# A change to a kernel

A Trainium2 kernel in raw Bass. Each change is traced through the code before it is run; then its result is given, and at the end why.

## The inputs

From the reference program:

~~~python
D_MODEL = 1024
BATCH = 1
SEQ = 512
DEPTH = 1
CHUNK = 64
POOL_WIDTH = 1024
POOL_WINDOWS = (2, 4, 8, 16)
POOL_GROUPS = len(POOL_WINDOWS)
POOL_GROUP_WIDTH = POOL_WIDTH // POOL_GROUPS
HGRN_WIDTH = 1024
HGRN_EXPAND = 128
HGRN_HEADS = HGRN_WIDTH // HGRN_EXPAND
HGRN_HEAD_V = HGRN_WIDTH // HGRN_HEADS
MIX_WIDTH = POOL_WIDTH + HGRN_WIDTH
IN_WIDTH = 2 * POOL_WIDTH + 4 * HGRN_WIDTH
EPS = 1e-6
N_BRANCH = 4
BRANCH_WIDTH = 512
Q_BLOCK = 128
GM_GROUPS = 4
GM_CHUNK = 128
GM_GROUP_DIM = BRANCH_WIDTH // GM_GROUPS
DSA_HEADS = 4
DSA_HEAD_DIM = BRANCH_WIDTH // DSA_HEADS
DSA_LATENT = 128
IDX_HEADS = 4
IDX_DIM = 64
TOPK_MAX = 256
CONV_WIDTH = 3
FOX_HEADS = 4
FOX_HEAD_DIM = BRANCH_WIDTH // FOX_HEADS
W = BRANCH_WIDTH
IN_SPLITS = (
    W, W, W,
    W, DSA_LATENT, IDX_HEADS * IDX_DIM, IDX_DIM, IDX_HEADS, W,
    W, W, W, W,
    W, W, W, FOX_HEADS, W,
    N_BRANCH * D_MODEL,
)
IN_WIDTH_2 = sum(IN_SPLITS)
_drawn_inputs = setup_inputs
def setup_inputs(seed=0):
    out = dict(first_inputs(seed))
    for name, value in second_inputs(seed + 1).items():
        if name != "x":
            out[name + "_2"] = value
    return out
def setup_inputs(seed=0):
    import zlib
    import numpy as np
    out = dict(_drawn_inputs(seed))
    spreads = {}
    factors = {'ada_b': 4.162,
     'pool_scale': 5.148,
     'hgrn_norm_w': 4.024,
     'norm_post_w': 3.37,
     'gm_ln_g_2': 21.889,
     'gm_ln_b_2': 51.127,
     'gm_b_s_2': 10.353,
     'dsa_kv_g_2': 8.0,
     'fox_b_f_2': 29.96}
    for name, (base, spread) in spreads.items():
        noise = np.random.default_rng([zlib.crc32(name.encode()), seed]).standard_normal(out[name].shape)
        drawn = base * np.exp(spread * noise) if base else spread * noise
        out[name] = __import__('jax').numpy.asarray(drawn.astype(out[name].dtype))
    for name, factor in factors.items():
        out[name] = (out[name] * factor).astype(out[name].dtype)
    return out
~~~

## The kernel

This version passes the check below. Parts that the changes do not touch are left out, as marked.

~~~python
import numpy as np
import concourse.bass as bass
from concourse import mybir
from contextlib import ExitStack
P = 128
S = 512
TT = S // P
D = 1024
KT = D // P
HEADS = 8
C = 64
NC = S // C
EPS = 1e-6
U = 1024
RING = 5
# ... lines 16 to 24 left out
ORDER = [u for u in FETCH if u[0] == "fk"]
# ... lines 26 to 32 left out
for kind in ("bs", "bq", "av", "au", "az"):
# ... lines 34 to 36 left out
for kind in ("dq", "dk", "dv", "bz", "dz"):
# ... lines 38 to 40 left out
ORDER += [("w2", j) for j in range(8)]
ADA = ("ada", "gate_ada")
FETCH += ORDER[KT:]
UNIT = {u: n for n, u in enumerate(ORDER)}
USED = [u for u in ORDER if u[0] not in ADA]
STEP = {u: k for k, u in enumerate(USED)}
ADA_RING = 8
# ... lines 48 to 50 left out
WIDTH = {"fk": 7 * P, "pw": 512, "bs": 2 * SIDE}
TOKEN_UNITS = {"i": 4, "wo": 8, "bs": 4, "av": 4, "dv": 4, "w2": 4}
# ... lines 53 to 60 left out
BY_DVE = ("gp", "gh", "pw", "az", "bz", "cz", "dz", "cx", "cb", "br", "w2")
GATE_ORDER = [u for u in USED if u[0] in GATES]
RESULT = {}
FREED = []
_freed = {"act": 0, "dve": 0}
for _kind, _j in USED:
    _per = TOKEN_UNITS.get(_kind, 1)
    if _j % _per:
        continue
    RESULT[_kind, _j // _per] = len(FREED)
    if _kind == "fk" and _j:
        continue
# ... lines 73 to 82 left out
HALVES = [0, 1, 2, 4, 8, 16, 32, 64]
NL = len(HALVES)
_first = STEP["q", 4]
LEVEL_AT = {USED[_first + n]: m for m, n in enumerate([*range(0, 16, 2), 20, 22, 24, 26, 28, 29, 30, 31])}
WIDEN_AT = {USED[STEP[u] + 1]: m for u, m in LEVEL_AT.items()}
assert len(LEVEL_AT) == len(WIDEN_AT) == 2 * NL and STEP["q", 7] < _first + 20 and USED[_first + 33] == ("gh", 0)
B = 32
NS = NL - 2
LEVEL_BANKS = {}
# ... lines 92 to 99 left out
HEAD_AT = {u: n for n, u in enumerate([("gh", j) for j in range(8)] + [("wo", 0), ("wo", 1)])}
# ... lines 101 to 113 left out
TOPK_STEPS = [3, 3, 3, 0, 2, 2, 1, 1, 1, 1, 1, 1] + 15 * [2]
# ... lines 115 to 119 left out
TOGETHER = {("wo", 15): 4, ("bs", 2): 3, ("w2", 7): 2}
# ... lines 121 to 123 left out
def topk_rounds(slot):
    if slot not in range(len(TOPK_STEPS)):
        return []
    first = sum(TOPK_STEPS[:slot])
    return [(1 + i // ROUNDS, i % ROUNDS) for i in range(first, min(first + TOPK_STEPS[slot], 3 * ROUNDS))]
# ... lines 129 to 133 left out
for _name, _n in (("c", 8), ("ada_b", 16), ("pre_w", 8), ("pool_scale", 8), ("lb", 8), ("nw", 1),
                  ("conv_w", 12)):
    PAR[_name] = slice(_at, _at + _n)
    _at += _n
NPAR = _at
def program(nc, dram, out):
    f32, f32r, bf16, i32 = mybir.dt.float32, mybir.dt.float32r, mybir.dt.bfloat16, mybir.dt.int32
    ALU, ACT, AX = mybir.AluOpType, mybir.ActivationFunctionType, mybir.AxisListType
    with ExitStack() as ctx:
# ... lines 143 to 162 left out
        gate_post = at("gate_post", R_GP, [P, D])
# ... lines 164 to 178 left out
        def cols(n):
# ... lines 180 to 182 left out
        ss_h, rstd_h, ss_kv, rstd_kv, ss_o, rstd_o = (cols(n) for n in (4, 4, 4, 4, 8, 8))
        top_max, top_neg, row_sum, row_inv = cols(32), cols(32), cols(32), cols(32)
        bn, bn_mean, rstd_v, cum_q, idx_w, top8, bf_col, pick_f, forget_tok = (
            cols(n) for n in (24, 8, 4, 16, 16, 8, 1, 8, 16))
        x_in = at("x_in", R_V, [P, TT, D])
        ada_raw = [at("ada_raw0", R_K, [P, ADA_RING // 2, U]), at("ada_raw1", R_B, [P, ADA_RING // 2, U])]
        turn_x = at("turn_x", R_H, [P, TT, P])
        squares = at("squares", R_G, [P, D])
# ... lines 191 to 194 left out
        junk = at("junk", R_X, [P, D])
# ... lines 196 to 204 left out
        values = at("values", R_V, [P, TT, D])
# ... lines 206 to 224 left out
        x_again = at("x_again", R_V, [P, TT, D])
        x2_at = at("x2", R_B, [P, TT, D])
        x2 = [x2_at[:, t, :] for t in range(TT)]
        gate_row = at("gate_row", R_HT + 16384, [P, D])
        post_row = at("post_row", R_HT + 20480, [P, D])
        kv_row = at("kv_row", R_H + 8192, [P, P])
        norm_row = at("norm_row", R_H, [P, D])
        x2_normed = at("x2_normed", R_K, [P, TT, D])
        left_squares, y_squares = at("left_squares", R_X, [P, TT, S]), at("y_squares", R_X + 4096, [P, S])
        first_hi, first_lo = at("first_hi", R_G, [P, U], f32r), at("first_lo", R_G + 4096, [P, U], f32r)
        x2_squares = at("x2_squares", R_H + 4096, [P, D])
# ... lines 236 to 274 left out
        final_row = at("final_row", R_K, [P, D])
        assert M + 33024 <= nc.sbuf_usable_end, (M, nc.sbuf_usable_end)
        acc = [ctx.enter_context(nc.psum_tensor(f"acc{n}", [P, S], f32)) for n in range(4)]
        side = [ctx.enter_context(nc.psum_tensor(f"side{n}", [P, S], f32)) for n in range(4)]
        def sem(name):
            return ctx.enter_context(nc.semaphore(name))
# ... lines 281 to 287 left out
        unit_used = sem("unit_used")
        freed = {"act": sem("freed_act"), "dve": sem("freed_dve")}
# ... lines 290 to 310 left out
        mixp_hi_made, mixp_made = sem("mixp_hi_made"), sem("mixp_made")
        gate_summed = sem("gate_summed")
        y_squared, y_bias_made, y_rstd, x2_made = sem("y_squared"), sem("y_bias_made"), sem("y_rstd"), sem("x2_made")
        left_squared = sem("left_squared")
        tiles_made, f_heads_made = sem("tiles_made"), sem("f_heads_made")
        x2_rstd, x2_norm_made, x2T_made, h2_hi_made, h2_made = (
            sem(n) for n in ("x2_rstd", "x2_norm_made", "x2T_made", "h2_hi_made", "h2_made"))
        small_rows, up_here, spatial_here, masked = sem("small_rows"), sem("up_here"), sem("spatial_here"), sem("masked")
        lat_rstd, lat_made, idxT_made, idxT_copied = sem("lat_rstd"), sem("lat_made"), sem("idxT_made"), sem("idxT_copied")
        dots_made, relu_made, cut_made = sem("dots_made"), sem("relu_made"), sem("cut_made")
        relu_used, sel_made = sem("relu_used"), sem("sel_made")
        latq_made, latq_copied = sem("latq_made"), sem("latq_copied")
        logits_made, max_made, exp_made, probs_made = sem("logits_made"), sem("max_made"), sem("exp_made"), sem("probs_made")
        turned, bank2_read, summed, bank3_read = (
            sem(n) for n in ("turned", "bank2_read", "summed", "bank3_read"))
        bn_made, bn_rstd, v_made, mixed_made, mixed_read = (
            sem(n) for n in ("bn_made", "bn_rstd", "v_made", "mixed_made", "mixed_read"))
        y_final, y_hi_made, y_made = sem("y_final"), sem("y_hi_made"), sem("y_made")
        fgt_made, fgt_abs, fgt_ln, fgt_sum, fgt_hi, fgt_ready = (
# ... lines 330 to 335 stand in the diff
            by, n = FREED[result]
            eng.wait_ge(freed[by], n)
        def wait_read(eng, use):
            copies, n = banks_read(use)
            eng.wait_ge(level_copied if copies == "level" else outer_copied, n)
        def wait_tile(eng, end, t):
            if t < TT - 1:
                eng.wait_ge(tiles_made, (TT - 1) * GROUP_ENDS.index(end) + t + 1)
            else:
                eng.wait_ge(unit_used, STEP[end] + 1)
        def split_at(k):
            if USED[k] == ("bs", 0):
                return first_hi[:, :], first_lo[:, :]
            return w_hi[:, k % SPLITS, :], w_lo[:, k % SPLITS, :]
        def ada_tile(j):
            return ada_raw[j % ADA_RING // 4][:, j % 4, :]
        def gate_e(n):
            return silu_e[:, :] if n < 16 else silu_e2[:, :]
        def level_view(tile, half):
            return tile.rearrange("p (n w) -> p n w", w=2 * half)
        block = ctx.enter_context(nc.Block())
        @block.sync
        def _(sp):
            for kind, j in FETCH:
                if kind == "x":
                    sp.dma_start(x_in[:, j, :], dram["x"][j * P:(j + 1) * P, :]).then_inc(x_here[j], 16)
                    continue
                if kind == "ada":
                    last = j - ADA_RING
                    if last >= 0:
                        sp.wait_ge(ada_summed, ada_count("ada", last))
                        if last == 3:
                            sp.wait_ge(mod_summed, 2)
                    sp.dma_start(ada_tile(j), dram["ada"][j, :, :]).then_inc(ada_in[j % ADA_RING], 16)
                    continue
                n = UNIT[kind, j]
                if n >= RING:
                    last = ORDER[n - RING]
                    if last[0] == "gate_ada":
                        sp.wait_ge(ada_summed, ada_count(*last))
                    else:
                        sp.wait_ge(lo_made, STEP[last] + 1)
                if kind == "gate_ada":
                    src = dram["ada_w"][j * P:(j + 1) * P, 2 * D:3 * D]
                else:
                    src = dram[kind][j if kind != "wo" else j // 8 * 8 + wo_pair(j), :, :]
                width = WIDTH.get(kind, U)
                sp.dma_start(raw[:, n % RING, 0:width], src).then_inc(raw_in[n % RING], 16)
            out_tiles = out.rearrange("(t p) d -> p t d", p=P)
            for t in range(TT):
                sp.wait_ge(left_made, t + 1)
                sp.wait_ge(out_made, t + 1)
                sp.dma_start(out_tiles[:, t, :], x2[t]).then_inc(stored, 16)
            sp.wait_ge(stored, 16 * TT)
        @block.gpsimd
        def _(pool):
# ... lines 392 to 417 left out
            def window_sums(g):
# ... lines 419 to 422 left out
                for r in range(g + 1):
                    dst, shift = sums[r % 2], 1 << r
                    reach += shift
                    ins = nc.gpsimd.tensor_tensor(out=dst[:, :, reach:], in0=src[:, :, reach:],
                                                  in1=src[:, :, reach - shift:16 + S - shift], op=ALU.add)
# ... lines 428 to 439 left out
            pool.wait_ge(unit_used, STEP["gh", 7] + 1)
# ... lines 441 to 447 left out
            for o, name in enumerate(("w_uk", "w_uv")):
# ... lines 449 to 462 left out
            pool.wait_ge(unit_used, STEP["br", 2 * KT - 1] + 1)
            pool.dma_start(final_row[:, :], dram["final_g"].partition_broadcast(P)).then_inc(final_here, 16)
        @block.scalar
        def _(act):
# ... lines 467 to 471 left out
            def split_hi(k):
                kind, j = USED[k]
                n, width = UNIT[kind, j], WIDTH.get(kind, U)
                act.wait_ge(raw_in[n % RING], 16 * (n // RING + 1))
                if k >= SPLITS and (kind, j) != ("bs", 0):
                    act.wait_ge(unit_used, k - SPLITS + 1)
                nc.scalar.activation(split_at(k)[0][:, 0:width], raw[:, n % RING, 0:width], ACT.Copy)\
# ... lines 479 to 486 left out
            def rstd_of_x(t):
                then(nc.scalar.activation(rstd[:, t:t + 1], ss[:, t:t + 1], ACT.Ln, scale=1.0 / D, bias=EPS))
# ... lines 489 to 498 left out
            def copy_xT(kt):
                act.wait_ge(xT_made, kt) if kt < 7 else act.wait_ge(x7_made, 1)
                nc.scalar.activation(hT_full[:, kt, :], (acc + side)[kt][:, :], ACT.Copy).then_inc(xT_copied, 1)
# ... lines 502 to 518 left out
            def copy_out(dst, result, by, **more):
                nc.scalar.activation(dst, acc[result % 4][:, :], ACT.Copy, **more).then_inc(by, 1)
            def enter_second_block():
                def square_y(t):
                    wait_tile(act, ("wo", 15), t)
                    nc.scalar.activation(y_squares[:, :], acc[(RESULT["wo", 1] + t) % 4][:, :], ACT.Square,
                                         accum_out=ss_y[:, 4 + t:5 + t]).then_inc(y_squared, 1)
                def rstd_of_y(t):
                    act.wait_ge(y_squared, t + 1)
                    then(nc.scalar.activation(rstd_y[:, t:t + 1], ss_y[:, 4 + t:5 + t], ACT.Ln, scale=1.0 / D,
                                              bias=ss_y[:, 8 + t:9 + t]))
                    nc.scalar.activation(rstd_y[:, t:t + 1], rstd_y[:, t:t + 1], ACT.Exp, scale=-0.5).then_inc(y_rstd, 1)
                def rstd_of_x2(t):
                    act.wait_ge(x2_made, t + 1)
                    then(nc.scalar.activation(x2_squares[:, :], x2[t], ACT.Square, accum_out=ss_h[:, t:t + 1]))
                    then(nc.scalar.activation(rstd_h[:, t:t + 1], ss_h[:, t:t + 1], ACT.Ln, scale=1.0 / D, bias=EPS))
                    nc.scalar.activation(rstd_h[:, t:t + 1], rstd_h[:, t:t + 1], ACT.Exp, scale=-0.5).then_inc(x2_rstd, 1)
                def upper_h2(t):
                    for n in (2 * t, 2 * t + 1):
                        act.wait_ge(x2T_made, n + 1)
                        half = n % 2
                        nc.scalar.activation(hT_hi[:, 4 * half:4 * half + 4, t * P:(t + 1) * P],
# ... lines 541 to 562 left out
            def side_slot(slot):
# ... lines 564 to 569 left out
                for s in SUM_AT.get(slot, []):
                    if s % 4 == 3:
# ... lines 572 to 577 left out
                        else:
                            tok = slice((q % TT) * P, (q % TT + 1) * P)
                            nc.scalar.activation(y_raw["d"][:, :, tok], side[3][:, :].rearrange("p (h s) -> p h s", s=P),
# ... lines 581 to 623 left out
            def copy_outer(m):
                act.wait_ge(scores_made, m + 1)
                pair, l = m // NL, m % NL
                if l == NS:
                    ps = side[LEVEL_BANKS[m][0] % 4]
                    for b in (0, 2):
                        ins = nc.scalar.activation(blocks(attn[pair], b, b + 1),
                                                   ps[b * B:(b + 1) * B, :].rearrange("p (n s) -> p n s", s=B), ACT.Copy)
                    ins.then_inc(outer_copied, 1)
                else:
                    for i, use in enumerate(LEVEL_BANKS[m]):
# ... lines 635 to 640 left out
            for k, (kind, j) in enumerate(USED):
# ... lines 642 to 653 left out
                if g is not None:
                    act.wait_ge(d_made, g + 1)
                    if g:
                        act.wait_ge(unit_used, STEP["pw", g - 1] + 1)
# ... lines 658 to 672 left out
                if (kind, j) not in EARLIER and (kind, j) not in GROUP_ENDS and k >= KT:
                    act.wait_ge(unit_used, k + 1)
                if (kind, j) == ("fk", KT - 1):
                    for h in range(HEADS - 1):
                        if h < HEADS - 2:
                            act.wait_ge(f_heads_made, h + 1)
                        else:
                            act.wait_ge(unit_used, k + 1)
                        nc.scalar.activation(forget_g[:, h, :], (acc + side)[h][:, :], ACT.Exp, scale=-1.0)\
                            .then_inc(freed["act"] if h < 4 else side_f_read, 1)
                if kind == "f":
                    nc.scalar.activation(forget_g[:, j, :], acc[RESULT[kind, j] % 4][:, :], ACT.Exp, scale=-1.0)\
                        .then_inc(freed["act"], 1)
                if kind == "q":
                    nc.scalar.activation(queries[:, j, :], acc[RESULT[kind, j] % 4][:, :], ACT.Copy)\
                        .then_inc(freed["act"], 1)
                if kind == "u":
                    if j >= 2:
                        act.wait_ge(d_lo_made, j // 2)
                    nc.scalar.activation(u_pad[:, j % 2, 16:], acc[RESULT[kind, j] % 4][:, :], ACT.Copy)\
                        .then_inc(freed["act"], 1)
# ... lines 694 to 701 left out
                if (kind, j % 4) == ("i", 3):
                    act.wait_ge(d_lo_made, 4)
                    for t in range(TT):
                        r = RESULT["i", j // 4] + t
                        wait_tile(act, (kind, j), t)
                        nc.scalar.activation(values[:, t, (j // 4) * S:(j // 4 + 1) * S], acc[r % 4][:, :], ACT.Copy)\
                            .then_inc(freed["act"], 1)
# ... lines 709 to 714 left out
                if (kind, j) == ("wo", 7):
                    for t in range(TT):
                        r = RESULT["wo", 0] + t
                        wait_tile(act, (kind, j), t)
                        nc.scalar.activation(y_left[:, t, :], acc[r % 4][:, :], ACT.Copy).then_inc(freed["act"], 1)
# ... lines 720 to 726 left out
                if (kind, j) == ("bs", 3):
                    for t in range(TT):
                        wait_tile(act, (kind, j), t)
                        nc.scalar.activation(side_tok[:, t, :], acc[(RESULT["bs", 0] + t) % 4][:, 0:SIDE], ACT.Copy)\
                            .then_inc(freed["act"], 1)
# ... lines 732 to 792 left out
                if kind == "ga":
                    if j >= 2:
                        wait_freed(act, RESULT["br", (j - 2) // 2] + j % 2)
                    nc.scalar.activation(sig[:, j % 2, :], acc[r % 4][:, :], ACT.Sigmoid).then_inc(freed["act"], 1)
# ... lines 797 to 801 left out
                if (kind, j) == ("w2", 3):
                    for t in range(TT):
                        wait_freed(act, RESULT["w2", 0] + t)
                        nc.scalar.activation(h_squares[:, t, :], x2[t][:, 0:S], ACT.Square, accum_out=ss_o[:, t:t + 1])\
                            .then_inc(h_sq, 1)
                if (kind, j) == ("w2", 7):
                    act.wait_ge(left_scaled, 1)
                    for t in range(TT):
                        wait_freed(act, RESULT["w2", 1] + t)
# ... lines 811 to 820 left out
        def _(dve):
# ... lines 822 to 826 left out
            def add_ada(kind, j):
# ... lines 828 to 834 left out
                else:
                    nc.vector.scalar_tensor_tensor(out=gate_post[:, :], in0=raw[:, n % RING, :], scalar=silu_c[:, j:j + 1],
                                                   in1=gate_post[:, :], op0=ALU.mult, op1=ALU.add).then_inc(ada_summed, 1)
# ... lines 838 to 878 left out
            def split_lo(k):
                kind, j = USED[k]
                n, width = UNIT[kind, j], WIDTH.get(kind, U)
# ... lines 882 to 888 left out
                hi, lo = split_at(k)
                nc.vector.tensor_tensor(out=lo[:, 0:width], in0=raw[:, n % RING, 0:width],
                                        in1=hi[:, 0:width].bitcast(f32), op=ALU.subtract).then_inc(lo_made, 1)
# ... lines 892 to 908 left out
            def widen_products(m):
# ... lines 910 to 918 left out
                half = HALVES[l]
# ... lines 920 to 925 left out
            def copy_level(m):
                pair, l = m // NL, m % NL
                half, ps, dst = HALVES[l], side[LEVEL_BANKS[m][0] % 4], near[pair]
# ... lines 929 to 941 left out
            def bound_gate(n):
                dve.wait_ge(silu_exp, n + 1)
                nc.vector.tensor_scalar(gate_e(n), gate_e(n), 1.0, 1.0e19, ALU.add, ALU.min).then_inc(silu_bound, 1)
            def finish_gate(n, result, dst):
                dve.wait_ge(silu_sig, n + 1)
                ins = nc.vector.tensor_tensor(out=dst, in0=acc[result % 4][:, :], in1=gate_e(n), op=ALU.mult)
                ins.then_inc(freed["dve"], 1)
# ... lines 949 to 996 left out
            def enter_second_block():
                def make_x2(t):
# ... lines 999 to 1003 left out
                    nc.vector.tensor_tensor(out=x2[t][:, S:D], in0=x2[t][:, S:D], in1=x_again[:, t, S:D], op=ALU.add)\
                        .then_inc(freed["dve"], 1)
                    nc.vector.scalar_tensor_tensor(out=x2[t][:, 0:S], in0=y_left[:, t, :], scalar=rstd_y[:, t:t + 1],
                                                   in1=x_again[:, t, 0:S], op0=ALU.mult, op1=ALU.add).then_inc(x2_made, 1)
# ... lines 1008 to 1013 left out
                def lower_h2(t):
                    for n in (2 * t, 2 * t + 1):
                        dve.wait_ge(h2_hi_made, n + 1)
                        half = n % 2
# ... lines 1018 to 1066 left out
            def make_constants():
# ... lines 1068 to 1075 left out
                for l, half in list(enumerate(HALVES))[1:NS]:
                    then(nc.vector.tensor_scalar(junk[:, 0:B], later[:, :], float(half), None, ALU.is_ge))
                    then(nc.vector.scalar_tensor_tensor(out=level_mask[:, l, :], in0=later[:, :], scalar=float(2 * half),
# ... lines 1079 to 1085 left out
                then(nc.vector.tensor_scalar(one_low, low_b, -1.0, 1.0, ALU.mult, ALU.add))
# ... lines 1087 to 1091 left out
            then(nc.vector.tensor_scalar(tmp8, tmp8, 1.0, None, ALU.add))
# ... lines 1093 to 1096 left out
            nc.vector.tensor_tensor_reduce(out=squares[:, :], in0=x_in[:, 1, :], in1=x_in[:, 1, :], scale=1.0, scalar=0.0,
                                           op0=ALU.mult, op1=ALU.add, accum_out=ss[:, 1:2]).then_inc(x_squared, 1)
# ... lines 1099 to 1103 left out
            nc.vector.tensor_scalar(hT_full[:, 0, :], acc[0][:, :], scale_a[:, 0:1], mod[:, 0:1], ALU.mult, ALU.add)                .then_inc(h_full, 1)
# ... lines 1105 to 1112 left out
            for k, (kind, j) in enumerate(USED):
# ... lines 1114 to 1131 left out
                if before[0] in ("az", "bz", "cz"):
# ... lines 1133 to 1135 left out
                    dve.wait_ge(freed["dve"], FREED[RESULT[before]][1])
# ... lines 1137 to 1164 left out
                for h in GATES_AT.get((kind, j), []):
                    dve.wait_ge(f_sig, h + 1)
                    then(nc.vector.tensor_scalar(forget_g[:, h, :], forget_g[:, h, :], one_low[:, h:h + 1],
                                                 low_b[:, h:h + 1], ALU.mult, ALU.add))
                    nc.vector.tensor_scalar(keys[:, h, :], forget_g[:, h, :], -1.0, 1.0, ALU.mult, ALU.add)\
# ... lines 1170 to 1176 left out
                for h in range(HEADS - 1) if (kind, j) == ("fk", KT - 1) else [7] if kind == "f" else []:
# ... lines 1178 to 1181 left out
                    nc.vector.tensor_scalar(forget_g[:, h, :], forget_g[:, h, :], 1.0, 1.0e19, ALU.add, ALU.min)\
# ... lines 1183 to 1190 left out
                if kind == "pw":
                    dve.wait_ge(unit_used, k + 1)
                    wait_freed(dve, RESULT["gp", 2 * j + 1])
                    for o in range(2):
                        r = RESULT["pw", j] + o
                        nc.vector.scalar_tensor_tensor(out=mix_pool[:, 2 * j + o, :], in0=acc[r % 4][:, :],
                                                       scalar=par[:, PAR["pool_scale"]][:, 2 * j + o:2 * j + o + 1],
                                                       in1=silu_out[:, o, :], op0=ALU.mult, op1=ALU.mult)\
                            .then_inc(freed["dve"], 1)
# ... lines 1200 to 1204 left out
                if (kind, j) == ("wo", 10):
                    dve.wait_ge(gate_summed, 2)
                    dve.wait_ge(rows_here, 32)
                    for o in range(2):
                        half = slice(o * S, (o + 1) * S)
                        then(nc.vector.tensor_tensor(out=gate_row[:, half], in0=side[1 + o][:, :], in1=gate_row[:, half],
                                                     op=ALU.add))
                        then(nc.vector.tensor_tensor(out=gate_post[:, half], in0=gate_row[:, half], in1=post_row[:, half],
                                                     op=ALU.mult))
                    dve.wait_ge(left_squared, TT)
                    nc.vector.tensor_scalar(ss_y[:, 8:12], ss_y[:, 0:4], 1.0 / D, EPS, ALU.mult, ALU.add)\
# ... lines 1216 to 1235 left out
                if kind == "bq" and j:
                    w = (j + 1) * P
                    for h in range(4):
# ... lines 1239 to 1246 left out
                        else:
                            ins = nc.vector.scalar_tensor_tensor(out=sc, in0=relu[:, n % 2, 0:w], scalar=weight, in1=sc,
                                                                 op0=ALU.mult, op1=ALU.add)
# ... lines 1250 to 1260 left out
                if kind == "au" and j < 2:
                    for t in (2 * j, 2 * j + 1):
# ... lines 1263 to 1265 left out
                        nc.vector.scalar_tensor_tensor(out=v_norm[:, t, :], in0=v_norm[:, t, :],
                                                       scalar=rstd_v[:, t:t + 1], in1=ln_rows[:, 1, :],
                                                       op0=ALU.mult, op1=ALU.add).then_inc(v_made, 1)
                if kind == "cx":
                    wait_freed(dve, RESULT["cc", j])
                    dve.wait_ge(unit_used, k + 1)
                    if j == 0:
                        then(nc.vector.memset(conv_in[:, 0:2], 0.0))
                    nc.vector.tensor_tensor(out=conv_in[:, 2:], in0=acc[r % 4][:, :], in1=c_gate[:, :], op=ALU.mult)\
                        .then_inc(freed["dve"], 1)
# ... lines 1276 to 1278 left out
                    for tap in (1, 2):
                        then(nc.vector.scalar_tensor_tensor(out=conv[:, :], in0=conv_in[:, tap:tap + S],
                                                            scalar=taps[:, 4 * tap + j:4 * tap + j + 1], in1=conv[:, :],
                                                            op0=ALU.mult, op1=ALU.add))
                if kind == "cb":
                    dve.wait_ge(unit_used, k + 1)
                    nc.vector.tensor_tensor(out=y_raw["c"][:, j, :], in0=acc[r % 4][:, :], in1=conv[:, :], op=ALU.mult)\
                        .then_inc(freed["dve"], 1)
                if (kind, j) == ("dv", 3):
                    for t in (2, 3):
                        wait_tile(dve, (kind, j), t)
                        nc.vector.tensor_copy(fox_v[:, t, :], acc[(RESULT["dv", 0] + t) % 4][:, :])\
                            .then_inc(freed["dve"], 1)
                slot = k - SLOT0
                side_slot(slot)
                if slot in MIXED_AT:
# ... lines 1295 to 1297 left out
                    nc.vector.tensor_tensor(out=mixed[:, :].rearrange("p (c t) -> p c t", t=P),
                                            in0=side[g % 2][:, :].rearrange("p (c t) -> p c t", t=P),
                                            in1=mix_b[:, g, :].unsqueeze(1).broadcast_to([P, TT, P]), op=ALU.add)\
# ... lines 1301 to 1303 left out
                if slot == FORGET_AT:
                    dve.wait_ge(fgt_made, 1)
                    then(nc.vector.memset(forget_r[:, :].bitcast(f32), 0.0))
                    then(nc.vector.tensor_scalar(forget[:, 0, :], side[0][0:4, :], bf_col[0:4, :], None, ALU.add))
# ... lines 1308 to 1316 left out
                    nc.vector.tensor_tensor_scan(out=forget[:, 0, :], data0=forget[:, 1, :], data1=forget[:, 0, :],
                                                 initial=0.0, op0=ALU.mult, op1=ALU.add).then_inc(fgt_sum, 1)
                    dve.wait_ge(fgt_sum, 1)
                    dve.wait_ge(fgt_hi, 1)
                    then(nc.vector.tensor_tensor(out=forget[:, 1, :], in0=forget[:, 0, :],
                                                 in1=forget_r[0:4, :].bitcast(f32), op=ALU.add))
# ... lines 1323 to 1328 left out
                if kind == "br":
                    dve.wait_ge(unit_used, k + 1)
                    for o in range(2):
                        g = 2 * j + o
                        wait_freed(dve, RESULT["ga", g])
                        first = g % 4 == 0
                        if first and j >= 2:
                            dve.wait_ge(m_made, j // 2)
                        dst = merged[:, :] if first else merged_part[:, :]
                        nc.vector.tensor_tensor(out=dst, in0=acc[(r + o) % 4][:, :], in1=sig[:, g % 2, :], op=ALU.mult)\
                            .then_inc(freed["dve"], 1)
                        wait_freed(dve, r + o)
                        if not first:
                            ins = nc.vector.tensor_tensor(out=merged[:, :], in0=merged[:, :], in1=merged_part[:, :],
                                                          op=ALU.add)
# ... lines 1344 to 1352 left out
                if (kind, j) == ("w2", 3):
                    for t in range(TT):
                        r = RESULT["w2", 0] + t
                        wait_tile(dve, (kind, j), t)
                        nc.vector.tensor_tensor(out=x2[t][:, 0:S], in0=acc[r % 4][:, :], in1=x2[t][:, 0:S],
                                                op=ALU.add).then_inc(freed["dve"], 1)
                if (kind, j) == ("w2", 4):
                    dve.wait_ge(h_sq, 4)
                    dve.wait_ge(final_here, 16)
                    nc.vector.tensor_scalar(rstd_o[:, 4:8], ss_o[:, 0:4], 1.0 / D, EPS, ALU.mult, ALU.add)
                    for t in range(TT):
                        wait_freed(dve, RESULT["w2", 0] + t)
                        ins = nc.vector.tensor_tensor(out=x2[t][:, 0:S], in0=x2[t][:, 0:S], in1=final_row[:, 0:S],
                                                      op=ALU.mult)
                    ins.then_inc(left_scaled, 1)
                if (kind, j) == ("w2", 7):
                    def finish_right(t):
                        dve.wait_ge(h_rstd, t + 1)
                        nc.vector.scalar_tensor_tensor(out=x2[t][:, S:D], in0=x2[t][:, S:D], scalar=rstd_o[:, t:t + 1],
                                                       in1=final_row[:, S:D], op0=ALU.mult, op1=ALU.mult)\
# ... lines 1373 to 1381 stand in the diff
        @block.tensor
        def _(pe):
            def weights(k, first=True):
                if first:
                    pe.wait_ge(lo_made, k + 1)
                return split_at(k)
            def bank(result):
                if result >= 4:
                    wait_freed(pe, result - 4)
                return acc[result % 4]
            def product(ps, w, x, first, last):
                nc.tensor.matmul(ps, w[0], x[0], start=first, stop=False)
                nc.tensor.matmul(ps, w[0], x[1], start=False, stop=False)
                return nc.tensor.matmul(ps, w[1], x[0], start=False, stop=last)
            def panel(k, kind, j, early=None, midway=None):
                hi, lo = weights(k)
                ps = bank(RESULT[kind, j])
                for kt in range(KT):
                    if kt == 2 and early is not None:
                        early()
                    if kt == KT // 2 and midway is not None:
                        midway()
                    cols = slice(kt * P, (kt + 1) * P)
                    ins = product(ps[:, :], (hi[:, cols], lo[:, cols]), (hT_hi[:, kt, :], hT_lo[:, kt, :]),
                                  kt == 0, kt == KT - 1)
                ins.then_inc(unit_used, 1)
            def token_units(k, kind, j, source, width, x_ready=None, tile_done=None, early=None):
                per, count = TOKEN_UNITS[kind], TOGETHER.get((kind, j), 1)
                for t in range(TT):
                    r = RESULT[kind, j // per] + t
# ... lines 1412 to 1417 stand in the diff
                        ps = bank(r) if first else acc[r % 4]
                        for a in range(2):
                            x = source(2 * ((j - i) % per) + a)
                            cols = slice(a * width, (a + 1) * width)
                            if early is not None and (t, a) == (1, 0):
                                early()
                            ins = product(ps[:, 0:width], (x[0][:, tok], x[1][:, tok]), (hi[:, cols], lo[:, cols]),
                                          first and a == 0, last and a == 1)
                        if t == TT - 1:
                            ins.then_inc(unit_used, 1)
                    if (kind, j) in GROUP_ENDS and t < TT - 1:
                        ins.then_inc(tiles_made, 1)
                    if tile_done is not None:
                        tile_done(t)
            def level_scores(m):
                pair, l = m // NL, m % NL
                half = HALVES[l]
                if l == 0:
                    wait_freed(pe, RESULT["q", 4 * pair + 3])
# ... lines 1437 to 1444 left out
                for h in range(4):
                    k, q = keys[:, 4 * pair + h, :], queries[:, 4 * pair + h, :]
                    if half == C:
                        ps = side[LEVEL_BANKS[m][h // 2] % 4]
                        for t in range(TT):
                            n0 = (h % 2 * TT + t) * C
                            ins = nc.tensor.matmul(ps[0:C, n0:n0 + C], k[:, t * P:t * P + C], q[:, t * P + C:(t + 1) * P],
                                                   start=True, stop=True)
                        continue
                    ps = side[LEVEL_BANKS[m][0] % 4]
                    for b in range(S // B):
                        tok = slice(b * B, (b + 1) * B)
                        if half == B:
                            if b % 2:
                                continue
                            width, right = B, q[:, (b + 1) * B:(b + 2) * B]
                        elif half:
                            width, right = B // 2, level_view(q[:, tok], half)[:, :, half:]
                        else:
                            width, right = B, q[:, tok]
                        p0, n0 = b % 4 * B, (h * TT + b // 4) * width
                        ins = nc.tensor.matmul(ps[p0:p0 + B, n0:n0 + width], k[:, tok], right, start=True, stop=True)
# ... lines 1467 to 1485 left out
            def head_output(n):
# ... lines 1487 to 1489 left out
                for t in range(TT):
                    cols = slice(t * P, (t + 1) * P)
                    nc.tensor.matmul(side[3][:, cols], values[:, t, n * P:(n + 1) * P], attn[n // 4][:, n % 4, cols],
                                     start=(t == 0), stop=False)
                pe.wait_ge(states_made, n + 1)
                for c in range(1, TT):
                    cols = slice(c * P, (c + 1) * P)
                    ins = nc.tensor.matmul(side[3][:, cols], states[:, c - 1, :], queries[:, n, cols],
# ... lines 1498 to 1540 left out
            def logits(s):
                q, h = s // 4 % TT, s % 4
                w = (q + 1) * P
                ps = side[s % 2]
                tok = slice(q * P, (q + 1) * P)
                if s >= 2:
                    pe.wait_ge(exp_made, s - 1)
                if s < SPARSE:
# ... lines 1549 to 1552 left out
                    nc.tensor.matmul(ps[:, 0:w], lat_q[:, h, tok], latT[:, 0:w], start=True, stop=False)
                    bias = sel_of[q] if q else causal16[:, :]
                    ins = nc.tensor.matmul(ps[:, 0:w], ident16[:, :], bias, start=False, stop=True)
                else:
# ... lines 1557 to 1560 left out
                    nc.tensor.matmul(ps[:, 0:w], fox_q[:, h, tok], fox_k[:, h, 0:w], start=True, stop=False)
                    nc.tensor.matmul(ps[:, 0:w], pick[:, h:h + 1].broadcast_to([36, P]), forget_r[:, 0:w],
                                     start=False, stop=False)
                    ins = nc.tensor.matmul(ps[:, w - P:w], ident16[:, :], causal16[:, :], start=False, stop=True)
# ... lines 1565 to 1600 left out
            def turn_tile(t, kt):
                return nc.tensor.matmul((acc + side)[kt][:, t * P:(t + 1) * P], x_in[:, t, kt * P:(kt + 1) * P],
                                        turn_x[:, t, :], start=True, stop=True)
            def sum_mod(kt):
# ... lines 1605 to 1610 left out
                for o in range(2):
                    ps = side[3][:, 8 * o + kt:8 * o + kt + 1]
                    for strip in direct:
                        at_ = (strip % 4) * 256 + o * P
                        nc.tensor.matmul(ps, ada_tile(j)[:, at_:at_ + P], silu_c[:, strip:strip + 1],
                                         start=(strip == direct[0]), stop=False)
                    pe.wait_ge(ada_summed, ada_count("ada", j))
                    for a in range(2):
                        ins = nc.tensor.matmul(ps, ada_acc[:, kt % 2, a, o * P:(o + 1) * P], ones[:, 0:1],
                                               start=(a == 0 and not direct), stop=(a == 1))
                ins.then_inc(mod_summed, 1)
            for _ in range(EARLY_WORK):
                nc.tensor.matmul(acc[0][:, 0:P], ident[:, :], ident[:, :], start=True, stop=True)
# ... lines 1624 to 1635 left out
            for k, (kind, j) in enumerate(USED):
                if (kind, j) in EARLIER:
                    continue
                head = HEAD_AT.get((kind, j))
                if kind == "fk":
                    hi, lo = weights(k)
                    pe.wait_ge(h_lo, j + 1)
                    for h in range(HEADS - 1):
                        cols = slice(h * P, (h + 1) * P)
# ... lines 1645 to 1647 left out
                        ins = product((acc + side)[h][:, :], (hi[:, cols], lo[:, cols]), (hT_hi[:, j, :], hT_lo[:, j, :]),
# ... lines 1649 to 1656 left out
                    ins.then_inc(unit_used, 1)
# ... lines 1658 to 1663 left out
                if kind == "br":
                    hi, lo = weights(k)
                    for o in range(2):
                        name = "abcd"[2 * (j % 2) + o]
                        pe.wait_ge(y_made, 1 + FINAL.index((name, 3)))
                        ps = bank(RESULT[kind, j] + o)
                        for kt in range(4):
                            cols = slice((4 * o + kt) * P, (4 * o + kt + 1) * P)
                            ins = product(ps[:, :], (hi[:, cols], lo[:, cols]),
                                          (y_hi[name][:, kt, :], y_lo[name][:, kt, :]), kt == 0, kt == 3)
                    ins.then_inc(unit_used, 1)
                if kind == "w2":
                    pe.wait_ge(m_made, 2 * (j % 4) + 2)
                    token_units(k, kind, j, lambda kt: (m_hi[:, kt, :], m_lo[:, kt, :]), S)
                if kind == "pw":
                    pe.wait_ge(d_lo_made, j + 1)
                    hi, lo = weights(k)
                    for o in range(2):
                        ps = bank(RESULT[kind, j] + o)
                        for a in range(2):
                            cols = slice(a * 256 + o * P, a * 256 + (o + 1) * P)
                            ins = product(ps[:, :], (hi[:, cols], lo[:, cols]), (d_hi[:, a, :], d_lo[:, a, :]),
                                          a == 0, a == 1)
                    ins.then_inc(unit_used, 1)
# ... lines 1688 to 1710 left out
                if (kind, j) == ("bq", 0):
                    pe.wait_ge(lat_made, TT)
                    for t in range(TT):
                        for n, src in enumerate((lat[:, t, :], side_tok[:, t, P:2 * P], side_tok[:, t, 2 * P:3 * P],
# ... lines 1715 to 1717 left out
                if kind == "bq" and j:
                    pe.wait_ge(idxT_copied, 4)
                    w = (j + 1) * P
                    for h in range(4):
                        if j > 1:
                            pe.wait_ge(relu_made, 4 * (j - 2) + h + 1)
                        rows = slice((h % 2) * 64, (h % 2 + 1) * 64)
# ... lines 1725 to 1792 left out
    arrays["w2"] = strips(a["w_out_2"][0], 512)
# ... lines 1794 to 1811 left out
~~~

## The check

Each version is built for the chip and then run in the instruction-level simulator with its race detector on. The run must end, and the outputs must be finite and agree with the reference within bounds. A version can fail by a data race, a semaphore race, a deadlock, NaN or inf, wrong values, a read of memory that it has not written, or a refusal by the build. The simulator fills memory that was never written with NaN and refuses most reads of bytes that still belong to an earlier tile.

## Change 1, to the kernel above

~~~diff
--- before.py
+++ after.py
@@ -330,6 +330,7 @@
             sem(n) for n in ("fgt_made", "fgt_abs", "fgt_ln", "fgt_sum", "fgt_hi", "fgt_ready"))
         cum_made, cum_read, pick_made = sem("cum_made"), sem("cum_read"), sem("pick_made")
         m_sum, m_hi_made, m_made = sem("m_sum"), sem("m_hi_made"), sem("m_made")
+        half_made = sem("half_made")
         h_sq, h_rstd, left_scaled, left_made, out_made, final_here = (
             sem(n) for n in ("h_sq", "h_rstd", "left_scaled", "left_made", "out_made", "final_here"))
         def wait_freed(eng, result):
@@ -1373,9 +1374,19 @@
                             .then_inc(out_made, 1)
                     for t in range(TT):
                         r = RESULT["w2", 1] + t
-                        wait_tile(dve, (kind, j), t)
-                        nc.vector.tensor_tensor(out=x2[t][:, S:D], in0=acc[r % 4][:, :], in1=x2[t][:, S:D],
-                                                op=ALU.add).then_inc(freed["dve"], 1)
+                        if t < TT - 1:
+                            wait_tile(dve, (kind, j), t)
+                            nc.vector.tensor_tensor(out=x2[t][:, S:D], in0=acc[r % 4][:, :], in1=x2[t][:, S:D],
+                                                    op=ALU.add).then_inc(freed["dve"], 1)
+                        else:
+                            dve.wait_ge(half_made, 1)
+                            nc.vector.tensor_tensor(out=x2[t][:, S:S + 256], in0=acc[r % 4][:, 0:256],
+                                                    in1=x2[t][:, S:S + 256], op=ALU.add)
+                            finish_right(t - 1)
+                            wait_tile(dve, (kind, j), t)
+                            nc.vector.tensor_tensor(out=x2[t][:, S + 256:D], in0=side[0][:, 0:256],
+                                                    in1=x2[t][:, S + 256:D], op=ALU.add).then_inc(freed["dve"], 1)
+                            continue
                         if t:
                             finish_right(t - 1)
                     finish_right(TT - 1)
@@ -1412,6 +1423,22 @@
                     tok = slice(t * P, (t + 1) * P)
                     if x_ready is not None:
                         x_ready(t)
+                    if kind == "w2" and j >= per and t == TT - 1:
+                        if j == per:
+                            bank(r)
+                        for half, ps in enumerate((acc[r % 4], side[0])):
+                            for i in range(count - 1, -1, -1):
+                                first, last = (j - i) % per == 0, (j - i) % per == per - 1
+                                hi, lo = weights(k - i, False)
+                                for a in range(2):
+                                    x = source(2 * ((j - i) % per) + a)
+                                    cols = slice(a * width + half * 256, a * width + (half + 1) * 256)
+                                    ins = product(ps[:, 0:256], (x[0][:, tok], x[1][:, tok]), (hi[:, cols], lo[:, cols]),
+                                                  first and a == 0, last and a == 1)
+                            if half == 0 and last:
+                                ins.then_inc(half_made, 1)
+                        ins.then_inc(unit_used, 1)
+                        continue
                     for i in range(count - 1, -1, -1):
                         hi, lo = weights(k - i, t == 0)
                         first, last = (j - i) % per == 0, (j - i) % per == per - 1
~~~

### Trace

1. Hunks in order.
 - Hunk 1 creates the semaphore `half_made`.
 - Hunk 2 changes the DVE tail at `("w2", 7)`. Tiles 0 to 2 keep their form. Tile 3 waits `half_made >= 1`, adds `acc[r % 4][:, 0:256]` into `x2[3][:, 512:768]`, runs `finish_right(2)`, calls `wait_tile`, adds `side[0][:, 0:256]` into `x2[3][:, 768:1024]`, increments `freed["dve"]` and continues.
 - Hunk 3 changes `token_units` on PE. For `kind == "w2" and j >= per and t == TT - 1` two column halves are made, one in `acc[r % 4]` and one in `side[0]`. It touches `half_made` and `unit_used`, then continues past the old `i` loop.

2. Trips that enter the new PE branch. `TOKEN_UNITS["w2"]` is 4, so `per` = 4 and j is 4, 5, 6 or 7. `TOGETHER` holds `("w2", 7): 2`, so unit 7 is issued with count 2 and handles j - i = 6 and then 7. The definition of `EARLIER` is left out, but `if (kind, j) in EARLIER: continue` and `weights(k - i, ...)` only make sense if `("w2", 6)` is skipped in the PE loop. The branch therefore runs for j = 4 (count 1), j = 5 (count 1) and j = 7 (count 2).

3. Are the start flags right in both halves? At j = 4, `first` is True, and a = 0 starts `acc[r % 4]` in half 0 and `side[0]` in half 1. These are separate PSUM tensors of [P, 512] fp32, one bank each. The Trainium skill's PSUM page says that a first matmul clears the bits of the whole bank over the quadrants written. Here each start clears its own bank only, and no other group is open there by the printed lines. At j = 5 and j = 7 nothing starts, so sums accumulate. At j = 7, i = 0, `last` is True. The flags hold.

4. Are the weight columns right? `width` is S = 512. Half 0 with a = 0 takes 0:256 and with a = 1 takes 512:768; half 1 takes 256:512 and 768:1024. Outputs are 256 wide. On the DVE side, `x2` columns 512:768 take half 0 and 768:1024 take half 1. The mapping is correct. Each add has one PSUM input and one SBUF input, which is legal for VectorE.

5. Is `acc[r % 4]` free at the first write? At j = 4, `bank(r)` performs the wait on result r - 4 before any matmul of tile 3. Later units of the same group need no new wait. That closes on `if j == per: bank(r)`.

6. Is `side[0]` free? Its last printed users are `logits(s)` with `side[s % 2]`, read by exp on ScalarE, plus forget and mixed work. `br` on PE waits `y_made` for all four branches, and `w2` waits `m_made`, so the attention results have passed through before PE reaches `w2`. The chain in between is partly left out. By what is printed, no reader of `side[0]` appears to remain.

7. `half_made`. At j = 4 and 5, `last` is False after the `i` loop, so there is no increment. At j = 7, after i = 0 in half 0, `last` is True and the last matmul of that half increments to 1. The DVE's wait for 1 is met exactly once. Half 1 writes another bank while DVE reads `acc[r % 4]`, so no collision arises there.

8. `unit_used`. The old code stands with its indentation inside the `i` loop: `for i in range(count - 1, -1, -1):` is at 20 columns, and `if t == TT - 1:` with `ins.then_inc(unit_used, 1)` is at 24 and 28. It thus increments once per unit: two times for count 2, four times for `("wo", 15)`. In the new branch `ins.then_inc(unit_used, 1)` stands at the level of `for half, ps in ...`, outside both loops. How many increments result per trip? For count 1 it gives one, as before. For j = 7 it gives one where the old code gave two.

9. Real numbers. Let K = `STEP["w2", 7]`, the last index of `USED`, since `ORDER += [("w2", j) for j in range(8)]` comes last. Units 0 to K - 2 have given one increment each, so the count is K - 1 after `("w2", 5)`. The other waits of the form `unit_used >= k + 1` require this one-per-unit count. Could the total before be higher? A surplus would make those earlier waits pass ahead of their matmuls, and the starting version passes with the race detector on, so the count is exact. The new tile 3 of unit 7 raises it to K. Nothing later increments it, because PE has no unit after this one and the new `continue` skips the old increment.

10. Who waits for more? DVE tile 3 calls `wait_tile(dve, (kind, j), t)` with t = 3. Its `t < TT - 1` arm is not taken, so it executes `eng.wait_ge(unit_used, STEP[end] + 1)`, which is K + 1. The value stays K, so DVE blocks there for ever. The add from `side[0]` is never issued and its `freed["dve"]` increment is missing. ScalarE then blocks in `wait_freed(act, RESULT["w2", 1] + 3)`, `out_made` never reaches 4, and sync never gets past `sp.wait_ge(out_made, t + 1)` at t = 3.

11. Tiles 0 to 2 of unit 7 are handled by the old path and `tiles_made` is incremented three times, so DVE reaches tile 3. Their `unit_used` increments do not exist, since `t == TT - 1` is false there.

12. `finish_right(2)` now comes before DVE frees tile 3. It needs `h_rstd >= 3`, and the ScalarE lines that make it are left out. If they computed the third value only after tile 3's `wait_freed`, DVE would stop one instruction sooner, again as a hang. This point cannot be settled from the printed lines and does not alter the class of failure.

13. Weighing. Flags, columns, bank reuse and `half_made` hold. The missing second `unit_used` increment at count 2 is certain on every schedule, and no printed race precedes it. The forecast is that the run stalls with DVE waiting for K + 1 while `unit_used` stands at K.

Verdict before the run: it deadlocks (chance of passing: 3 in 100).

### Result

The version deadlocked.

~~~text
DeadlockException: Deadlock detected!
simulate(): machine quiescent with 12 timeline(s) still parked — deadlock:
  Core 0: DVE is stuck at I-4639 (TensorTensor, kernel.py:1387): unit_used (Sem117) is 180 and must be >= 181. Everything found on this core that adds to it has run; PE I-11122 (Matmult, kernel.py:1406) is the last in program order.
  Core 0: PL is stuck at I-11137 (EventSemaphore, just after kernel.py:465): barrier_Pool_Activation_PE_DVE_SP_gather (Sem96) is 1 and must be >= 4. ACT I-11128 (Drain, just after kernel.py:819) would add 1, but comes 5 instructions after I-2437, where ACT is stuck; 2 more instructions would add to it.
  Core 0: PE is stuck at I-11131 (EventSemaphore, just after kernel.py:1406): barrier_Pool_Activation_PE_DVE_SP_release (Sem97) is 0 and must b
~~~

## Trying a fix

Steps 8 to 10 found this fault. The message has DVE at the `side[0]` add needing `unit_used` 181, which is K + 1, while it stands at 180, which is K; PE's I-11122 was the last adder. The repair must supply one increment per unit, after its last half.

~~~diff
--- before.py
+++ after.py
@@ -1436,7 +1436,8 @@
                                     ins = product(ps[:, 0:256], (x[0][:, tok], x[1][:, tok]), (hi[:, cols], lo[:, cols]),
                                                   first and a == 0, last and a == 1)
+                                if half:
+                                    ins.then_inc(unit_used, 1)
                             if half == 0 and last:
                                 ins.then_inc(half_made, 1)
-                        ins.then_inc(unit_used, 1)
                         continue
                     for i in range(count - 1, -1, -1):
~~~

Unit 6 now adds 1 after its last product in half 1, and unit 7 adds the next, so the count reaches 181 only when `side[0]` is complete. Counts 1 still give one increment. DVE had already passed `finish_right(2)`, so that wait is no cycle. The remaining risk is a hidden fault in the borrowed `side[0]`, whose earlier readers are partly left out, or in ScalarE's left-out tail. Chance of passing: 88 in 100.

The patched version passed the check.

The run confirms the count: DVE gets past its wait for 181, and the borrowed `side[0]` raised no race or wrong value. The patch cures the fault by restoring one increment per unit, the last on the product that completes `side[0]`. It gives up nothing of the change: the halves and the early `finish_right(2)` stay. It does not show a chip's behaviour, as the patched version was not run on one.

## Why change 1 failed

The rule comes from the code: each entry of `USED` adds one to `unit_used`, also where `TOGETHER` hands several units to one call, and `wait_tile` relies on it with `STEP[end] + 1`. Before the change the increment stood inside the `i` loop, which kept the rule for any count. A chip would hang too (not run): the Trainium skill's page on debugging hangs names an unsatisfiable semaphore wait as a cause.

The trace in hindsight. The forecast was right, and steps 8 to 10 decided it. Step 2 took the skipping of `("w2", 6)` as implied by the left-out `EARLIER`; the count in the message fits it. Step 6 rested on left-out lines for the reuse of `side[0]`; the patched version uses the same bank, and the check raises nothing there. Step 10's exact place for sync leans on the unseen increments of `left_made`. Step 12's doubt is settled: DVE was stuck at the `side[0]` add, which comes after `finish_right(2)`, so the third `h_rstd` had arrived.

To carry over. When a new branch replaces a loop that increments a counting semaphore once per unit, count the increments for each case, also the one that handles several units together, and compare the running count with every wait on that semaphore.
